# A change to a kernel

A Trainium2 kernel in raw Bass. Each change is traced through the code before it is run; then its result is given, and at the end why.

## The inputs

From the reference program:

~~~python
D_MODEL = 1024
BATCH = 1
SEQ = 512
DEPTH = 2
N_MIXERS = 2
N_A_LAYERS = (DEPTH + 1) // 2
N_B_LAYERS = DEPTH // 2
EPS = 1e-6
HG_HEADS = 6
HG_KDIM = 128
HG_VDIM = 128
HG_CHUNK = 64
HG_F = HG_HEADS * HG_KDIM
HG_V = HG_HEADS * HG_VDIM
MLA_HEADS = 6
MLA_Q_LORA = 384
MLA_KV_LORA = 256
MLA_NOPE = 128
MLA_ROPE = 64
MLA_QK = MLA_NOPE + MLA_ROPE
MLA_VDIM = 128
ROPE_THETA = 10000.0
Q_BLOCK = 128
MEM_LEN = 256
MEM_HEADS = 4
MEM_HDIM = 64
MEM_W = MEM_HEADS * MEM_HDIM
MIX_W = 768
OUT_W = MIX_W + MEM_W
HG_IN_W = 2 * HG_F + 2 * HG_V + MEM_W
MLA_IN_W = MLA_Q_LORA + MLA_KV_LORA + MLA_ROPE + MEM_W
D_FF = 2816
CONV_W = 3
DEPTH_2 = 1
CTX_LEN = 256
GRID_W = 64
W_CONV = 512
W_FNO = 512
N_FGROUPS = 4
N_HEADS = 8
HEAD_DIM = 64
W_ATTN = N_HEADS * HEAD_DIM
WIN_H = 8
WIN_W = 16
Q_BLOCK_W = 16
K_BLOCK_W = 2 * WIN_W
N_BRANCH = 3
NEG_INF = -1e30
D_IN = 4 * W_CONV + 2 * W_FNO + 4 * W_ATTN + N_BRANCH * D_MODEL
KV_LO = 4 * W_CONV + 2 * W_FNO + W_ATTN
def setup_inputs(seed=0):
    out = dict(first_inputs(seed))
    for name, value in second_inputs(seed + 1).items():
        if name != "x":
            out[name + "_2"] = value
    return out
def setup_inputs(seed=0):
    import zlib
    import numpy as np
    out = dict(_drawn_inputs(seed))
    spreads = {}
    factors = {'mix_norm_g': 3.416,
     'ffn_norm_g': 2.847,
     'mem_norm_g': 8.0,
     'mem_q_norm_g': 8.0,
     'mem_k_norm_g': 8.0,
     'conv_b': 2.941,
     'hg_lb_logits': 2.729,
     'hg_out_norm_g': 4.768,
     'mla_qa_norm_g': 8.0,
     'mla_kva_norm_g': 8.0,
     'mla_q_norm_g': 8.0,
     'mla_k_norm_g': 8.0,
     'ctx_2': 8.0,
     'c_ctx_2': 3.944,
     'norm_g_2': 5.454,
     'b_ada_2': 8.0,
     'b_in_2': 8.0,
     'b_conv_2': 64.0,
     'rpb_2': 200.0,
     'w_br_c_2': 2.769}
    for name, (base, spread) in spreads.items():
        noise = np.random.default_rng([zlib.crc32(name.encode()), seed]).standard_normal(out[name].shape)
        drawn = base * np.exp(spread * noise) if base else spread * noise
        out[name] = __import__('jax').numpy.asarray(drawn.astype(out[name].dtype))
    for name, factor in factors.items():
        out[name] = (out[name] * factor).astype(out[name].dtype)
    return out
~~~

## The kernel

This version passes the check below. Parts that the changes do not touch are left out, as marked.

~~~python
from contextlib import ExitStack
import numpy as np
import concourse.bass as bass
from concourse import mybir
from concourse.alu_op_type import AluOpType as ALU
F32, F32R, U32, I32 = mybir.dt.float32, mybir.dt.float32r, mybir.dt.uint32, mybir.dt.int32
ACT = mybir.ActivationFunctionType
AX = mybir.AxisListType.X
P, T, D, KC = 128, 512, 1024, 8
NMEM = 256
FF = 2816
FC = FF // P
HH = 6
SLOT = 2048
# ... lines 15 to 19 left out
S_M = S_Z0 + 6
S_Z0B = S_M + 4
S_O0 = S_Z0B + 7
# ... lines 23 to 70 left out
def build(nc, dr, out):
    KB = 1024
    base = 16512
    RAW, WHI, WLO, HR, XT, CONST, SCR, WORK = (base + KB * k for k in (0, 16, 32, 48, 80, 96, 106, 118))
    def at(name, off, shape, dt=F32):
        return nc.alloc_sbuf_tensor_at(name, shape, dt, offset=off)
    wraw = at("wraw", RAW, [P, 2, SLOT])
    whi = at("whi", WHI, [P, 2, SLOT], F32R)
    wlo = at("wlo", WLO, [P, 2, SLOT], F32R)
# ... lines 80 to 93 left out
    rstd4 = scr[:, 0, :]
# ... lines 95 to 130 left out
    krow = [w("krow0", 76, [P, T]), w("krow1", 80, [P, T])]
# ... lines 132 to 181 left out
    with ExitStack() as ctx:
# ... lines 183 to 185 left out
        hi_ready, lo_ready = sem("hi_ready"), sem("lo_ready")
# ... lines 187 to 221 left out
        krow_in = sem("krow_in")
# ... lines 223 to 241 left out
        def spread(x, h):
            return x.to_broadcast([P, 3 * T // (2 * h), h])
# ... lines 244 to 253 left out
        FLAT = sum(JOBS, ())
        BANKED = tuple(j for j in FLAT if j[1] < 10)
        def place(pr, k):
            return BANKED.index((pr, k))
        def taken(pr, k):
            return sum(j not in (5, 6, 8) for _, j in FLAT[:FLAT.index((pr, k)) + 1])
        def finished(pr, k):
            return sum(j not in (2, 6) for _, j in BANKED[:place(pr, k) + 1])
        def chunks(n):
            return 2 if n < 8 else (n - 8) % 4 + 1
        def ctx_part(k):
            return scr[:, 1, NMEM * (k % 2):NMEM * (k % 2) + NMEM]
        def fill_bank(m):
            return ps[:, m % 3, :]
        @block.sync
        def _(sp):
            def load_x(q):
                sp.dma_start(xtok[:, :, 256 * q:256 * q + 256],
                             dr["x"].rearrange("a (t p) d -> p (a t) d", p=P)[:, :, 256 * q:256 * q + 256]).then_inc(x_in[q], 16)
            def load(s, src):
                if s >= 2:
                    sp.wait_ge(lo_ready, s - 1)
                wd = src.shape[1]
                sp.dma_start(wraw[:, s % 2, 0:wd], src).then_inc(raw_ready[s % 2], 16)
            def load_many(s0, n, dram):
                wd = dram.shape[2]
                i0 = 0
                while s0 + i0 < 2 or (n - i0) % 2:
                    load(s0 + i0, dram[i0])
                    i0 += 1
                with sp.Fori(0, (n - i0) // 2) as i:
                    for u in range(2):
                        s = s0 + i0 + u
                        src = dram[bass.ds(2 * i + (i0 + u), 1), :, :].rearrange("a p n -> (a p) n")
                        sp.wait_ge(lo_ready, 2 * i + (s - 1))
                        sp.dma_start(wraw[:, s % 2, 0:wd], src).then_inc(raw_ready[s % 2], 16)
            load(0, dr["w0"][0])
            for q in range(4):
                load_x(q)
            load(1, dr["w0"][1])
            with sp.Fori(0, (S_O0 - 3) // 2) as i:
                for u in range(2):
                    src = dr["w0"][bass.ds(2 * i + (2 + u), 1), :, :].rearrange("a p n -> (a p) n")
                    sp.wait_ge(lo_ready, 2 * i + (1 + u))
                    sp.dma_start(wraw[:, u, :], src).then_inc(raw_ready[u], 16)
            load(S_O0 - 1, dr["w0"][S_O0 - 1])
            load_many(S_O0, dr["w0b"].shape[0], dr["w0b"])
            load_many(S_D0, dr["wd0"].shape[0], dr["wd0"])
            load_many(S_Z1, 4, dr["w1"])
            def key_rows(pr):
                sp.wait_ge(m_rs, pr + 1)
# ... lines 305 to 312 stand in the diff
                    key_rows(j // 2 - 1)
            load(S_O1, dr["w1o"][0])
            load(S_O1 + 1, dr["w1o"][1])
            key_rows(2)
            load_many(S_O1 + 2, 24, dr["w1o"][2:26])
            load_many(S_D1, dr["wd1"].shape[0], dr["wd1"])
            load_many(S_QKV, dr["w2"].shape[0], dr["w2"])
            for tt in range(4):
                sp.wait_ge((y_scd, y_sca)[tt % 2], tt // 2 + 1)
                sp.dma_start(out[0, tt * P:(tt + 1) * P, :], ytok[:, tt, :]).then_inc(out_done, 16)
            sp.wait_ge(out_done, 64)
        @block.tensor
        def _(pe):
            mm = nc.tensor.matmul
            def three(o, wsl, asl, K, moving_w=False):
                for k in range(K):
                    for n, (a, b) in enumerate(((0, 0), (0, 1), (1, 0))):
                        l, r = (wsl(a, k), asl(b, k)) if not moving_w else (asl(b, k), wsl(a, k))
                        last = mm(o, l, r, start=(k == 0 and n == 0), stop=(k == K - 1 and n == 2))
                return last
            def wv(par, cols, width=256, off=0, n=P):
                return lambda a, k: (whi, wlo)[a][:, par, k * cols + off:k * cols + off + n]
            acts = [hh, hl]
            def hv_(k0=0):
                return lambda a, k: acts[a][:, k0 + k, :]
            def first_slot(S, q, ready=split_done, act=None, order=range(8)):
                x = act or hv_()
                pe.wait_ge(lo_ready, S + 1)
                for j, k in enumerate(order):
                    pe.wait_ge(ready, q + j + 1)
                    for b in range(2):
                        o, w_ = ps[:, 2 * (S % 2) + b, :], wv(S % 2, 256, off=b * P)
                        mm(o, w_(0, k), x(0, k), start=(j == 0), stop=False)
                        mm(o, w_(0, k), x(1, k), start=False, stop=False)
                        last = mm(o, w_(1, k), x(0, k), start=False, stop=(j == 7))
                last.then_inc(used, 1)
            def raw_slot(S, nx, n, free):
                pe.wait_ge(emptied, free)
                first_slot(S, 8 * nx, nx_lo)
                norm_sum(n)
            def slot_loop(S, n, body, lead=1, q=None, early=False, raw=None):
                if raw is None:
                    pe.wait_ge(emptied, S - 1 if early else S)
                i0 = n % 2
                if raw is not None:
                    raw_slot(S, *raw)
                    pe.wait_ge(emptied, S)
                    pe.wait_ge(lo_ready, S + 2)
                    body((S + 1) % 2).then_inc(used, 1)
                    i0 = 2
                elif q is not None:
                    first_slot(S, q)
                    if not i0:
                        pe.wait_ge(lo_ready, S + 2)
                        body((S + 1) % 2).then_inc(used, 1)
                        i0 = 2
                elif i0:
                    pe.wait_ge(lo_ready, S + 1)
# ... lines 371 to 374 left out
                if m == 1:
                    for u in range(2):
                        s = S + i0 + u
                        pe.wait_ge(emptied, max(s - lead, S - 1 if early else S))
                        pe.wait_ge(lo_ready, s + 1)
                        body(s % 2).then_inc(used, 1)
                    return
                with pe.Fori(0, m) as i:
                    for u in range(2):
                        s = S + i0 + u
                        pe.wait_ge(emptied, 2 * i + (s - lead))
                        pe.wait_ge(lo_ready, 2 * i + (s + 1))
# ... lines 387 to 412 left out
            pe.wait_ge(lo_ready, 1)
# ... lines 414 to 428 left out
            def out_slots(S, q, early=False, act=None, order=range(8)):
# ... lines 430 to 437 left out
                pe.wait_ge(lo_ready, s + 1)
# ... lines 439 to 451 left out
            def out_rest(S, order, ready, q, act):
                pe.wait_ge(lo_ready, S + 2)
# ... lines 454 to 457 left out
                pe.wait_ge(lo_ready, S + 3)
                plain(S % 2, act).then_inc(used, 1)
                pe.wait_ge(emptied, S + 2)
                pe.wait_ge(lo_ready, S + 4)
# ... lines 462 to 467 left out
            def mid_slot(s):
                if s > 1:
                    pe.wait_ge(emptied, s - 1)
                pe.wait_ge(lo_ready, s + 1)
# ... lines 472 to 505 left out
            def mem_proj(l):
                def act(a, k):
                    return (mh, ml)[a][l][:, k, :]
                s = S_M + 2 * l
                pe.wait_ge(split_done, Q_MEM + 8 * l + 8)
                pe.wait_ge(emptied, s - 1)
                pe.wait_ge(lo_ready, s + 1)
# ... lines 513 to 517 left out
                pe.wait_ge(lo_ready, s + 1)
# ... lines 519 to 546 left out
            slot_loop(S_Z0B, 3, tok_major)
            pe.wait_ge(g_dve, 3)
            pe.wait_ge(emptied, S_Z0B + 3)
            for k in range(8):
# ... lines 551 to 568 left out
                s, b = S_Z0B + 3 + k // 2, k % 2
                if b == 0:
                    pe.wait_ge(emptied, s)
                    pe.wait_ge(lo_ready, s + 1)
# ... lines 573 to 652 left out
            for n in range(9):
# ... lines 654 to 662 left out
                else:
                    if n == 6:
                        pe.wait_ge(ho_u, 6)
                        pe.wait_ge(ho_sq, 6)
                        pe.wait_ge(lo_ready, S_O0 + 1)
# ... lines 668 to 685 left out
            def down_pair(S_D, layer, i):
                for n in range(2):
                    s = S_D + 2 * n
                    pe.wait_ge(emptied, 4 * i + (s - 2))
                    for hf in range(2):
                        pe.wait_ge(lo_ready, 4 * i + (s + hf + 1))
# ... lines 692 to 694 left out
                        for k in range(11):
                            for m, (a, b) in enumerate(((0, 0), (0, 1), (1, 0))):
                                last = mm(ps[:, 4 + n, :], (whi, wlo)[a][:, par, k * P:(k + 1) * P],
# ... lines 698 to 703 left out
            pe.wait_ge(lo_ready, S_Z1 + 2)
# ... lines 705 to 708 left out
            pe.wait_ge(lo_ready, S_Z1 + 3)
# ... lines 710 to 712 left out
            pe.wait_ge(lo_ready, s + 1)
# ... lines 714 to 718 left out
            def job(pr, k):
# ... lines 720 to 734 left out
                if k < 3:
                    if k == 0:
                        pe.wait_ge(lo_ready, s + 1)
# ... lines 738 to 741 left out
                elif k < 5:
                    if k == 3:
                        pe.wait_ge(lo_ready, s + 2)
# ... lines 745 to 764 left out
                elif k == 9:
                    pe.wait_ge(m_rs, pr + 1)
                    for x in range(4):
                        last = nc.tensor.transpose(ps[:, bank, x * P:(x + 1) * P], rstd4[:, x * P:(x + 1) * P], cc("ident"))
# ... lines 769 to 819 left out
            for n in range(21):
# ... lines 821 to 831 left out
                if n >= 17:
                    if n == 17:
                        pe.wait_ge(m_ev, taken(2, 11))
                        pe.wait_ge(lo_ready, S_O1 + 1)
# ... lines 836 to 876 left out
            pe.wait_ge(lo_ready, S_V + 1)
# ... lines 878 to 882 left out
            pe.wait_ge(lo_ready, S_V + 2)
# ... lines 884 to 889 left out
            for u in range(2):
                s = S_K + u
                pe.wait_ge(emptied, s - 1)
                pe.wait_ge(lo_ready, s + 1)
# ... lines 894 to 903 left out
            for s in (S_Q, S_Q + 1, S_Q + 2):
                pe.wait_ge(emptied, s - 1)
                pe.wait_ge(lo_ready, s + 1)
# ... lines 907 to 929 left out
            for n in range(17):
# ... lines 931 to 943 left out
                if n < 16:
                    s, m = W_FILL + n // 4, n // 2
                    if n % 4 == 0:
                        pe.wait_ge(lo_ready, s + 1)
# ... lines 948 to 962 left out
            pe.wait_ge(lo_ready, S_GC + 4)
            pe.wait_ge(emptied, S_GC + 3)
            plain((S_GC + 3) % 2).then_inc(used, 1)
            def branch(S, q, xh, xl):
                pe.wait_ge(split_done, q + 4)
                for s in (S, S + 1):
                    pe.wait_ge(emptied, S - 1)
                    pe.wait_ge(lo_ready, s + 1)
# ... lines 971 to 1001 left out
                        last = mm(y[:, :, c], xw[:, c, g, i * P:(i + 1) * P], dft[:, c, i, :], start=(i == 0), stop=(i == 1))
                last.then_inc(df_mm, 1)
            slot_loop(S_GF + 3, 1, plain, early=True)
            branch(S_BF, Q_BF, bhf, blf)
            def y_transposes(k):
                pe.wait_ge(yn_ready, k + 1)
                if 2 <= k < 6:
                    pe.wait_ge(y_ev, k - 1)
                bk = (4 if k < 6 else 0) + k % 2
                for tt in range(4):
                    last = nc.tensor.transpose(ps[:, bk, tt * P:(tt + 1) * P], yT[:, k, tt * P:(tt + 1) * P], cc("ident"))
                last.then_inc(y_tr, 1)
            pe.wait_ge(emptied, S_O2 - 1)
            first_slot(S_O2, Q_M2, order=Y2_ORDER)
            for s in (S_O2 + 1, S_O2 + 2):
                pe.wait_ge(emptied, s - 1)
                pe.wait_ge(lo_ready, s + 1)
                plain(s % 2).then_inc(used, 1)
                y_transposes(2 * (s - S_O2) - 2)
                y_transposes(2 * (s - S_O2) - 1)
            s = S_O2 + 3
            pe.wait_ge(emptied, s - 1)
            pe.wait_ge(lo_ready, s + 1)
            three(ps[:, 2 * (s % 2), :], wv(s % 2, 256), hv_(), 8).then_inc(half_used, 1)
            y_transposes(4)
            y_transposes(5)
            three(ps[:, 2 * (s % 2) + 1, :], wv(s % 2, 256, off=P), hv_(), 8).then_inc(used, 1)
            y_transposes(6)
            pe.wait_ge(sq_added, 8 * 5 + 7)
            pe.wait_ge(y_ev, 6)
            for tt in range(4):
                mm(ps[:, 4 + tt, 0:1], sqacc[:, tt * P:(tt + 1) * P], cc("ones", 0, 1), start=True, stop=False)
            y_transposes(7)
            pe.wait_ge(sq_ready, 8 * 5 + 8)
            for tt in range(4):
                last = mm(ps[:, 4 + tt, 0:1], tb[1][:, tt * P:(tt + 1) * P], cc("ones", 0, 1), start=False, stop=True)
            last.then_inc(sum_ready, 1)
        @block.gpsimd
        def _(pool):
            def lo(s, i=None, wd=SLOT):
                n = s + 1 if i is None else 2 * i + (s + 1)
                pool.wait_ge(hi_ready, n)
                nc.gpsimd.tensor_tensor(wlo[:, s % 2, 0:wd], wraw[:, s % 2, 0:wd], whi[:, s % 2, 0:wd].bitcast(F32),
                                        ALU.subtract).then_inc(lo_ready, 1)
            def lo_many(s0, n, wd=SLOT):
                if n % 2:
                    lo(s0, wd=wd)
                s0 += n % 2
                if n < 2:
                    return
                with pool.Fori(0, n // 2) as i:
# ... lines 1053 to 1059 stand in the diff
                h = 1 << k - 1
                for hf in range(2):
                    n = 2 * k + hf - 2
                    pool.wait_ge(lv_mm, 2 * k + hf + 1)
                    if k > 1:
                        pool.wait_ge(lv_t, n - 1)
                    left, total = pairs(hk, hf, h)[:, :, 0:h], pairs(hb, hf, h)
                    nc.gpsimd.tensor_tensor(left, left, spread(total[:, :, 2 * h - 1:2 * h], h), ALU.mult).then_inc(lv_k, 1)
                    pool.wait_ge(lv_k, n + 1)
                    nc.gpsimd.tensor_tensor(total[:, :, 2 * h - 1:2 * h], total[:, :, h - 1:h], total[:, :, 2 * h - 1:2 * h],
                                            ALU.mult).then_inc(lv_t, 1)
            lo_many(S_O0 + 1, S_D0 - S_O0 - 1)
            lo_many(S_D0, 16, DSLOT)
            lo_many(S_Z1, 4)
            lo(S_UQ, wd=1152)
            lo(S_UQ + 1, wd=1024)
            def rope(n, x, dst):
                pool.wait_ge(m_gain, n + 1)
                if n:
                    pool.wait_ge(m_sq, 5 * n - 2)
                else:
                    pool.wait_ge(rp_a, 2)
                nc.gpsimd.tensor_tensor(dst, x, cosT[:], ALU.mult).then_inc(m_rp, 1)
            def rope_add(n, dst):
                if n:
                    pool.wait_ge(m_ev, taken(n - 1, 7))
                else:
                    pool.wait_ge(rot_rd, 1)
                pool.wait_ge(m_rp, 2 * n + 1)
                nc.gpsimd.tensor_tensor(dst, dst, rtmp[:, 1, :], ALU.add).then_inc(m_rp, 1)
            rope(0, z1[:, 7, :], kr0[:])
            rope_add(0, kr0[:])
            for pr in range(3):
                rope(pr + 1, rtmp[:, 0, :], mqr[:, pr, :])
                if pr < 2:
                    lo(S_UQ + 2 * pr + 2, wd=1152)
                else:
                    lo(S_O1)
                rope_add(pr + 1, mqr[:, pr, :])
                if pr < 2:
                    lo(S_UQ + 2 * pr + 3, wd=1024)
            lo_many(S_O1 + 1, S_D1 - S_O1 - 1)
            lo_many(S_D1, 16, DSLOT)
            lo_many(S_QKV, 8)
            def bias(p):
                cb, hp = p // 4, p % 4
                off = (0, -8, -8, -16)[cb] + 16
                for e in range(2):
                    u = 2 * p + e
                    if u >= 4:
                        pool.wait_ge(w_mx, u - 3)
                    nc.gpsimd.tensor_tensor(wbm[:, u % 4, :].rearrange("p (r c) -> p r c", c=32), wbias[:, :, 2 * hp + e, off:off + 32],
                                            cc("winmask", 32 * cb, 32).unsqueeze(1).to_broadcast([P, 8, 32]),
# ... lines 1113 to 1122 left out
            lo_many(S_GC + 5, NS - S_GC - 5)
        @block.scalar
        def _(act):
# ... lines 1126 to 1134 left out
            def conv(s, i=None, step=2):
# ... lines 1136 to 1143 left out
                A(whi[:, s % 2, 0:wd], wraw[:, s % 2, 0:wd], ACT.Copy).then_inc(hi_ready, 1)
# ... lines 1145 to 1223 left out
            for l in range(2):
                conv_upto(S_M + 2 * l + 2)
                hn_sq_(H_KM + l, [(lambda: act.wait_ge(emptied, S_M + 2 * l + 1), (km0, km1)[l][:].rearrange("p a b -> p (a b)"))])
                conv_upto(S_M + 2 * l + 3)
# ... lines 1228 to 1233 left out
            for s in range(S_Z0B + 2, S_Z0B + 6):
                conv_upto(s)
            act.wait_ge(emptied, S_Z0B + 4)
# ... lines 1237 to 1239 left out
            act.wait_ge(emptied, S_Z0B + 6)
# ... lines 1241 to 1363 left out
            def hn_square(i, x):
                act.wait_ge(hn_mm, i - 1)
                A(sqbuf(i), x, ACT.Square).then_inc(hn_sq, 1)
            i0 = HN_AT[H_QM1]
            act.wait_ge(emptied, S_Z1 + 1)
            hn_square(i0, z1[:, 0, :])
            hn_square(i0 + 1, z1[:, 1, :])
            conv_upto(S_Z1 + 3)
            act.wait_ge(emptied, S_Z1 + 2)
            lat_hi(2)
            lat_hi(3)
            for j in range(2):
                hn_ln(H_QM1 + j, 1.0, cc("e64"))
            i0 = HN_AT[H_C1]
            hn_square(i0, z1[:, 2, :])
            hn_square(i0 + 1, z1[:, 3, :])
            conv_upto(S_UQ)
            act.wait_ge(emptied, S_Z1 + 3)
            lat_hi(4)
            lat_hi(5)
            hn_square(i0 + 2, z1[:, 4, :])
            hn_ln(H_C1, 1.0 / 384, cc("e1"))
            conv_upto(S_UQ + 1)
            act.wait_ge(emptied, S_Z1 + 4)
            lat_hi(6)
            A(sqk[0:64, :], z1[0:64, 7, :], ACT.Square).then_inc(krs, 1)
            hn_square(i0 + 3, z1[:, 5, :])
            hn_square(i0 + 4, z1[:, 6, :])
            hn_ln(H_C1 + 1, 1.0 / 256, cc("e1"))
            def squares_and_weights(pr, k):
                if k < 5:
                    act.wait_ge(m_ev, taken(pr, k))
                    if k == 0 and pr:
                        act.wait_ge(m_mm, finished(pr - 1, 8))
                    x = (mqn[:, 2 * pr, :], mqn[:, 2 * pr + 1, :], mqr[:, pr, :], mkn[:, 2 * pr, :], mkn[:, 2 * pr + 1, :])[k]
                    A(sqt[:, k, :], x, ACT.Square).then_inc(m_sq, 1)
                if k == 2:
                    conv_upto(S_UQ + 2 * pr + 2)
                elif k == 6:
                    conv_upto(S_UQ + 2 * pr + 3)
            def job(pr, k):
                if k in (5, 6):
                    if k == 5:
                        act.wait_ge(m_mm, finished(pr, k))
                        act.wait_ge(tok_ready, 1)
                    else:
                        act.wait_ge(used, S_UQ + 2 * pr + 2)
                    for a in range(2):
                        tt = 2 * (k - 5) + a
                        last = A(mv[:, tt, pr * 256:(pr + 1) * 256], ps[:, FB + place(pr, k) % 2, 256 * a:256 * a + 256], ACT.Copy,
                                 scale=rtok[:, tt:tt + 1])
                    last.then_inc(v_ev, 1)
                elif k == 8:
                    act.wait_ge(m_mm, finished(pr, k))
                    if pr:
                        act.wait_ge(krow_in, 32 * pr)
                    link(A(rstd4, ps[:, FB + place(pr, k) % 2, :], ACT.Ln, bias=cc("qke"), scale=cc("qks")))
                    A(rstd4, rstd4, ACT.Exp, scale=-0.5).then_inc(m_rs, 1)
            for pr, k in JOBS[0]:
                squares_and_weights(pr, k)
            for n in range(22):
                if n < 20:
                    wd = chunks(n) * P
                    act.wait_ge(g_mx, n + 1)
                    if n >= 2:
                        act.wait_ge(g_tp, 2 * n - 2)
                    elif n == 1:
                        act.wait_ge(m_rp, 1)
                        act.wait_ge(rot_mm, 1)
                    for e in range(2):
                        c = 2 * (n % 2) + e
                        q = 8 * (n // 4 - 2) + 2 * (n % 4) + e
                        A(prm[n % 2][:, e, 0:wd], ps[:, e, 0:wd], ACT.Exp, bias=nmx[:, c:c + 1], scale=rqt[:, q:q + 1] if n >= 8 else 1.0,
                          accum_out=sm[:, c:c + 1]).then_inc(g_ex, 1)
                if n in (13, 17, 21):
                    hi(oh1[:, 2 * (n // 4 - 3), :])
                if n < 20:
                    for pr, k in JOBS[n + 1]:
                        job(pr, k)
                if 1 <= n < 21:
                    nch = chunks(n - 1)
                    for e in range(2):
                        act.wait_ge(g_tp, 2 * n - 1 + e)
                        if n >= 2:
                            act.wait_ge(g_pv, n - 1)
                        A(ptm[:, e, 0:nch, :], ps[:, 4 + e, 0:nch * P].rearrange("p (c t) -> p c t", t=P), ACT.Copy).then_inc(g_pt, 1)
                if n < 20:
                    for pr, k in JOBS[n + 1]:
                        squares_and_weights(pr, k)
                if n in (5, 9):
                    hi(ohm[:, n // 4 - 1, :])
                elif n in (13, 17, 21):
                    hi(oh1[:, 2 * (n // 4 - 3) + 1, :])
                if n == 16:
                    act.wait_ge(v_ev, 6)
                    act.sem_inc(emptied, 3)
            conv_upto(S_O1 + 1)
            out_proj(S_O1, 3, "ffn1")
            rnorm(4, ps[:, 7, :], rstdn[:], 1.0 / D, cc("e1"))
            ffn_up(S_U1, 1)
            nc.scalar.preload_act_table_set("natural_log_exp_and_others")
            act.wait_ge(used, S_D1)
            act.dma_start(ctok[:], dr["ctx"].rearrange("a (t p) d -> p (a t) d", p=P)).then_inc(ctx_in, 16)
            def ctx_squares(n0):
                for n in range(n0, n0 + 2):
                    act.wait_ge(ev, 16)
                    if n:
                        act.wait_ge(msq_added, 8 + n - 1)
                    A(csq[:, n % 2, :], ctxT[:, n, :], ACT.Square).then_inc(msq_ready, 1)
            def ctx_hi(k):
                hi(ch[:, k, :], src=ctx_part(k), wd=NMEM)
# ... lines 1475 to 1592 left out
                    for m in {3: (0, 1), 5: (2, 3), 6: (4, 5), 7: (6,)}.get(k, ()):
                        y_out(m)
            rnorm(7, ps[:, 4:8, 0], rcol, 1.0 / D, cc("e1"))
            act.wait_ge(rstd_ready, 8)
            act.wait_ge(y_ev, 8)
            for tt in (1, 3):
                A(ytok[:, tt, :], ytok[:, tt, :], ACT.Copy, scale=rcol[:, tt:tt + 1]).then_inc(y_sca, 1)
        @block.vector
        def _(dve):
            V = nc.vector
            TT, TS, STT = V.tensor_tensor, V.tensor_scalar, V.scalar_tensor_tensor
            link = Chain(dve, ch_dve)
            state = {"q": 0, "pend": None}
            def flush():
                if state["pend"] is None:
                    return
                q, src, dh, dl = state["pend"]
                dve.wait_ge(thi_ready, q + 1)
                TT(dl, src, dh.bitcast(F32), ALU.subtract).then_inc(split_done, 1)
                state["pend"] = None
            def split(emit, dh, dl, src=None, wd=T):
                q = state["q"]
                t = (src if src is not None else tb[q % 2])[:, 0:wd]
                if q >= 2:
                    dve.wait_ge(split_done, q - 1)
                emit(t).then_inc(t_ready, 1)
                state["q"] += 1
                flush()
                state["pend"] = (q, t, dh, dl)
            def add_sq(n, k):
                i = 8 * n + k
                dve.wait_ge(sq_ready, i + 1)
                if k == 7:
                    dve.wait_ge(sq_added, i)
                    dve.sem_inc(sq_added, 1)
                elif k:
                    dve.wait_ge(sq_added, i)
                    TT(sqacc, sqacc, tb[k % 2], ALU.add).then_inc(sq_added, 1)
                else:
                    V.tensor_copy(sqacc, tb[k % 2]).then_inc(sq_added, 1)
            def add_msq(buf, n, k):
                i = 8 * n + k
                dve.wait_ge(msq_ready, i + 1)
                if k:
                    dve.wait_ge(msq_added, i)
                    TT(buf[:, 2, :], buf[:, 2, :], buf[:, k % 2, :], ALU.add).then_inc(msq_added, 1)
                else:
                    V.tensor_copy(buf[:, 2, :], buf[:, k % 2, :]).then_inc(msq_added, 1)
            def lo_x(nx, g, k):
                dve.wait_ge(nx_hi, 8 * nx + k + 1)
                STT(out=hl[:, k, :], in0=xT[:, k, :], scalar=vv(g, k), in1=hh[:, k, :].bitcast(F32),
# ... lines 1644 to 1650 stand in the diff
                if n == 1:
                    lo_w(0)
                if n >= 1:
                    lo_x(0, "mix0", n - 1)
            lo_x(0, "mix0", 7)
            lo_w(1)
            for n in range(8):
                add_sq(0, n)
            def empty(s):
                dve.wait_ge(used, s + 1)
            def bank(s, b):
                return ps[:, 2 * (s % 2) + b, :]
            def copy(dst, src):
                return TS(dst, src, 1.0, None, ALU.mult)
            def hn_apply(r, ops):
                dve.wait_ge(hn_rstd, r + 1)
                for n, (dst, src, g) in enumerate(ops):
                    ins = STT(out=dst, in0=src, scalar=g, in1=rst(r), op0=ALU.mult, op1=ALU.mult)
                ins.then_inc(hn_done, 1)
            def take_z0(s):
                j = s - S_Z0 if s < S_M else s - S_Z0B + 6
                empty(s)
                if 6 <= j < 9:
                    for q in range(2):
                        for a in range(2):
                            last = TS(hv[:, 2 * q + a, (j - 6) * 256:(j - 5) * 256], bank(s, q)[:, 256 * a:256 * a + 256],
                                      rtok[:, 2 * q + a:2 * q + a + 1], None, ALU.mult)
                else:
                    dst, n = (hq, 0) if j < 3 else (hk, 6) if j < 6 else (qm0, 18) if j < 10 else (hgate, 20)
                    for b in range(2):
                        last = TT(dst[:, 2 * j + b - n, :], bank(s, b) if j < 6 else ps[:, 6 + b, :], rstdn[:], ALU.mult)
                last.then_inc(emptied, 1)
            def ada_rows(r):
                dve.wait_ge(ada_used, 2 * r + 2)
                V.tensor_copy(arow[:, 2 * r:2 * r + 2, :].rearrange("p a b -> p (a b)"), ps[:, 6 + r % 2, :]).then_inc(ada_row, 1)
            def ada_groups(i, b0, n):
                dve.wait_ge(ada_t, i + 1)
                V.tensor_reduce(mod[:, 8 * b0:8 * b0 + 8 * n].rearrange("p (n c) -> p n c", c=2),
                                ps[:, 4:4 + n, :].rearrange("p b (n g r) -> p (b n) r g", g=4, r=32)[:, :, 0:2, :],
                                AX, ALU.add).then_inc(ada_sum, 1)
            dve.wait_ge(rstd_ready, 1)
            take_z0(0)
            for n in range(4):
                dve.wait_ge(tr, 8 + n + 1)
                V.tensor_copy(memT[:, 2 * n:2 * n + 2, :].rearrange("p a b -> p (a b)"), ps[:, 5 - n % 2, :]).then_inc(ev, 1)
            ada_rows(0)
            for k in range(8):
                add_msq(msq, 0, k)
            take_z0(1)
            take_z0(2)
            ada_rows(1)
            ada_rows(2)
            take_z0(3)
            ada_rows(3)
            take_z0(4)
            ada_rows(4)
            ada_rows(5)
# ... lines 1708 to 1715 stand in the diff
            ada_groups(0, 2, 4)
            def take_mem(l):
# ... lines 1718 to 1725 stand in the diff
            dve.wait_ge(ada_sum, 2)
            link(TT(mod.rearrange("p (n c) -> p n c", c=2), mod.rearrange("p (n c) -> p n c", c=2),
                    vv("bada", 0, 24).unsqueeze(2).to_broadcast([P, 24, 2]), ALU.add))
            TS(gsc, mod[:, 16:32], 1.0, None, ALU.add).then_inc(mod_ready, 1)
            dve.wait_ge(mod_ready, 1)
            link(TT(gsc.rearrange("p (n c) -> p n c", c=2), gsc.rearrange("p (n c) -> p n c", c=2),
                    vv("ng2", 0, 8).unsqueeze(2).to_broadcast([P, 8, 2]), ALU.mult))
            take_mem(1)
            for l in range(2):
                kk = (km0, km1)[l][:].rearrange("p a b -> p (a b)")
                hn_apply(H_KM + l, [(kk, kk, vv(f"mk{l}"))])
            l3 = vv("lb", 0, 18).rearrange("p (r h) -> p r h", h=HH)
            mxl, e3, sl = lbx[:, 18:24], lbx[:, 0:18].rearrange("p (r h) -> p r h", h=HH), lbt
            link(TT(mxl, l3[:, 0, :], l3[:, 1, :], ALU.max))
            link(TT(mxl, mxl, l3[:, 2, :], ALU.max))
            TT(e3, l3, mxl.unsqueeze(1).to_broadcast([P, 3, HH]), ALU.subtract).then_inc(g_dve, 1)
            take_z0(S_Z0B)
            dve.wait_ge(g_act, 1)
            link(TT(sl, e3[:, 0, :], e3[:, 1, :], ALU.add))
            link(TT(sl, sl, e3[:, 2, :], ALU.add))
            link(V.reciprocal(sl, sl))
            link(TT(lbt, e3[:, 0, :], sl, ALU.mult))
            link(TS(oml, lbt, -1.0, 1.0, ALU.mult, ALU.add))
            dve.wait_ge(g_act, 2)
            for h in range(HH):
                last = TS(hb[:, h, :], hk[:, h, :], oml[:, h:h + 1], lbt[:, h:h + 1], ALU.mult, ALU.add)
            last.then_inc(g_dve, 1)
            dve.wait_ge(g_dve, 2)
            TS(hk[:], hb[:], -1.0, 1.0, ALU.mult, ALU.add).then_inc(g_dve, 1)
            take_z0(S_Z0B + 1)
            take_z0(S_Z0B + 2)
            SC = float(P) ** -0.5
            dve.wait_ge(g_act, 3)
            for k in range(8):
                for hf in range(2):
                    dve.wait_ge(lv_mm, 2 * k + hf + 1)
                    if k == 0:
                        for h in range(3 * hf, 3 * hf + 3):
                            last = STT(out=hA[:, h, :].rearrange("p (c t) -> p c t", t=P), in0=ps[:, h, :].rearrange("p (c t) -> p c t", t=P),
                                       scalar=SC, in1=cc("ident").unsqueeze(1).to_broadcast([P, 4, P]), op0=ALU.mult, op1=ALU.mult)
                        last.then_inc(lv_cp, 1)
                        q = hq[:, 3 * hf:3 * hf + 3, :]
                        STT(out=q, in0=q, scalar=SC, in1=hb[:, 3 * hf:3 * hf + 3, :], op0=ALU.mult, op1=ALU.mult).then_inc(lv_q, 1)
                        continue
                    h = 1 << k - 1
                    if k > 1:
                        dve.wait_ge(lv_t, 2 * k + hf - 3)
                    right = pairs(hq, hf, h)[:, :, h:2 * h]
                    TT(right, right, spread(pairs(hb, hf, h)[:, :, h - 1:h], h), ALU.mult).then_inc(lv_q, 1)
                    n, l = 64 // h, 7 - k
                    msk = cc("lvl", 64 * l, 64).bitcast(U32).rearrange("p (g t) -> p g t", t=h)
                    src = ps[:, 3 * hf:3 * hf + 3, :].rearrange("p a t -> p (a t)").rearrange("p (c g t) -> p c g t", c=12, t=2 * h)[:, :, :, h:2 * h]
                    dst = hA[:, 3 * hf:3 * hf + 3, :].rearrange("p a t -> p (a t)").rearrange("p (c g t) -> p c g t", c=12, t=2 * h)[:, :, :, h:2 * h]
                    V.copy_predicated(dst, msk.unsqueeze(1).to_broadcast([P, 12, n, h]), src).then_inc(lv_cp, 1)
                if k % 2:
                    take_z0(S_Z0B + 3 + k // 2)
                if k in (2, 4, 6):
                    s = S_Z0B + 4 + k // 2
                    dve.wait_ge(hi_ready, s + 1)
                    TT(wlo[:, s % 2, :], wraw[:, s % 2, :], whi[:, s % 2, :].bitcast(F32), ALU.subtract).then_inc(lo_ready, 1)
# ... lines 1786 to 1818 left out
            def low(k, bank_, n):
                dve.wait_ge(y_hi, n + 1)
                TT(ol0[:, k, :], ps[:, bank_, :], oh0[:, k, :].bitcast(F32), ALU.subtract).then_inc(y_lo, 1)
# ... lines 1822 to 1862 left out
            def round_slot(s):
# ... lines 1864 to 1866 left out
                V.tensor_copy(whi[:, s % 2, :], wraw[:, s % 2, :]).then_inc(hi_ready, 1)
# ... lines 1868 to 1896 left out
            def ffn_up(S, layer):
# ... lines 1898 to 1900 left out
                with dve.Fori(0, 11) as i:
                    for u in range(2):
# ... lines 1903 to 1926 left out
                        TT(gl[:].rearrange("p c t -> p (c t)")[:, sl_], a,
                           gh[:].rearrange("p c t -> p (c t)")[:, sl_].bitcast(F32), ALU.subtract).then_inc(f_lo, 1)
            def ffn_down(S, n, nx=None, g=None, between={}):
                def use(k):
                    if g:
                        lo_x(nx, g, k)
                    add_sq(n, k)
                dve.wait_ge(f_lo, 22 * (n // 2))
                for k in range(8):
                    empty(S + 2 * k + 1)
                    x = xT[:, k, :]
                    TT(x, x, ps[:, 4 + k % 2, :], ALU.add).then_inc(emptied, 2)
                    if k:
                        use(k - 1)
                    if k in between:
                        between[k]()
                use(7)
                round_slot(S + 17)
            ffn_up(S_U0, 0)
            ffn_down(S_D0, 2, 2, "mix1")
            dve.wait_ge(pos_in, 16)
            link(V.tensor_copy(rtmp[:, 0, :], posi[:]))
            ang = rtmp[:, 0, :]
            link(TS(ang, ang, cc("inv"), None, ALU.mult))
            for j in range(2):
                n_, r_ = rtmp[:, 1, :], posf[:, j, :]
                link(TS(n_, ang, 1.0 / TWO_PI, 0.25 * j, ALU.mult, ALU.add))
                link(TS(n_, n_, MAGIC, -MAGIC, ALU.add, ALU.add))
                link(STT(out=r_, in0=n_, scalar=-C1, in1=ang, op0=ALU.mult, op1=ALU.add))
                link(STT(out=r_, in0=n_, scalar=-C2, in1=r_, op0=ALU.mult, op1=ALU.add))
                link(STT(out=r_, in0=n_, scalar=-C3, in1=r_, op0=ALU.mult, op1=ALU.add))
                if j:
                    link(TS(r_, r_, float(np.pi / 2), None, ALU.add))
                TS(r_, r_, 3.1415925, -3.1415925, ALU.min, ALU.max).then_inc(rp_d, 1)
            def lat_lo(c):
                dve.wait_ge(nl_hi, c - 1)
                STT(out=ll[:, c - 2, :], in0=z1[:, c, :], scalar=vv("qa", c - 2) if c < 5 else vv("kva", c - 5),
                    in1=lh[:, c - 2, :].bitcast(F32), op0=ALU.mult, op1=ALU.subtract).then_inc(nl_lo, 1)
            dve.wait_ge(rstd_ready, 4)
            for s in range(S_Z1, S_UQ):
                empty(s)
                for b in range(2):
                    last = TT(z1[:, 2 * (s - S_Z1) + b, :], bank(s, b), rstdn[:], ALU.mult)
                last.then_inc(emptied, 1)
                for c in ((), (2, 3), (4, 5), (6,))[s - S_Z1]:
                    lat_lo(c)
                if s == S_Z1 + 1:
                    for j in range(2):
                        hn_apply(H_QM1 + j, [(z1[:, j, :], z1[:, j, :], vv("mq1"))])
            def job(pr, k):
                if k in (5, 6, 8):
                    return
                b = krow[k - 10][:] if k >= 10 else ps[:, FB + place(pr, k) % 2, :]
                if k >= 10:
                    dve.wait_ge(krow_in, 32 * pr + 32)
                elif k == 2:
                    dve.wait_ge(used, S_UQ + 2 * pr + 1)
                else:
                    dve.wait_ge(m_mm, finished(pr, k))
                if k < 2:
                    TT(mqn[:, 2 * pr + k, :], b, rstd, ALU.mult).then_inc(m_ev, 1)
                elif k == 2:
                    TT(mqr[:, pr, :], b, rstd, ALU.mult).then_inc(m_ev, 1)
                    dve.wait_ge(m_ev, taken(pr, k))
                    if pr:
                        dve.wait_ge(m_rp, 2 * pr + 2)
                    TS(rtmp[:, 0, :], mqr[:, pr, :], vv("qnr"), None, ALU.mult).then_inc(m_gain, 1)
                    dve.sem_inc(emptied, 1)
                elif k < 5:
                    TT(mkn[:, 2 * pr + k - 3, :], b, rstd2[:], ALU.mult).then_inc(m_ev, 1)
                elif k == 7:
                    dve.wait_ge(m_rp, 2 * pr + 2)
                    TT(rtmp[:, 1, :], b, sinT[:], ALU.mult).then_inc(m_ev, 1)
                elif k == 9:
                    q = 8 * pr
                    V.tensor_copy(rqt[:, q:q + 8].rearrange("p (i e) -> p i e", e=2),
                                  b.rearrange("p (i g t) -> p i g t", i=4, t=32)[:, :, 0:2, 0]).then_inc(m_ev, 1)
                else:
                    e = k - 10
                    h, rows = 2 * pr + e, slice(64 * e, 64 * e + 64)
                    STT(out=mkn[:, h, :], in0=mkn[:, h, :], scalar=qkn, in1=b, op0=ALU.mult, op1=ALU.mult)
                    TT(mkr[rows, pr, :], kr0[rows, :], b[rows, :], ALU.mult).then_inc(m_ev, 1)
            def norm(n):
                wd, c = chunks(n) * P, 2 * (n % 2)
                dve.wait_ge(g_ex, 2 * n + 2)
                link(V.reciprocal(rc[:, c:c + 2], sm[:, c:c + 2]))
                for e in range(2):
                    x = prm[n % 2][:, e, 0:wd]
                    TS(x, x, rc[:, c + e:c + e + 1], None, ALU.mult).then_inc(g_pn, 1)
            def take_head(h):
                split(lambda t: copy(t, ps[:, 6 + h % 2, :]), oh1[:, h, :], ol1[:, h, :])
            dve.wait_ge(hn_rstd, H_C1 + 1)
            job(0, 0)
            job(0, 1)
            dve.wait_ge(krs, 1)
            TS(z1[:, 7, :], z1[:, 7, :], vv("knr"), None, ALU.mult).then_inc(m_gain, 1)
            job(0, 2)
            V.tensor_copy(identr[:], cc("ident"))
            V.tensor_copy(causalr[:], cc("causal"))
            link(TT(qkn, vv("qnn"), vv("knn"), ALU.mult))
            dve.wait_ge(rot_mm, 1)
            dve.wait_ge(rp_a, 2)
            TT(rtmp[:, 1, :], ps[:, 6, :], sinT[:], ALU.mult).then_inc(rot_rd, 1)
            for n in range(20):
                wd, c = chunks(n) * P, 2 * (n % 2)
                dve.wait_ge(g_sc, n + 1)
                if n < 8:
                    V.tensor_reduce(nmx[:, c:c + 2], ps[:, 0:2, 0:wd], AX, ALU.max, negate=True).then_inc(g_mx, 1)
                else:
# ... lines 2036 to 2216 left out
            link(TT(xw[:, 1], xc[:, 0], xc[:, 2], ALU.subtract))
            TT(xc[:, 0], xc[:, 1], xc[:, 3], ALU.add)
            link(TT(xc[:, 2], xc[:, 1], xc[:, 3], ALU.subtract))
            TT(xw[:, 2], xw[:, 0], xc[:, 0], ALU.subtract)
            TT(xw[:, 3, :, re], xw[:, 1, :, re], xc[:, 2, :, im], ALU.subtract)
# ... lines 2222 to 2224 left out
            link(TT(xw[:, 1, :, im], xw[:, 1, :, im], xc[:, 2, :, re], ALU.subtract))
# ... lines 2226 to 2386 left out
~~~

## The check

Each version is built for the chip and then run in the instruction-level simulator with its race detector on. The run must end, and the outputs must be finite and agree with the reference within bounds. A version can fail by a data race, a semaphore race, a deadlock, NaN or inf, wrong values, a read of memory that it has not written, or a refusal by the build. The simulator fills memory that was never written with NaN and refuses most reads of bytes that still belong to an earlier tile.

## Change 1, to the kernel above

~~~diff
--- before.py
+++ after.py
@@ -305,8 +305,8 @@
                 if pr:
                     sp.wait_ge(m_ev, taken(pr - 1, 11))
                 for e in range(2):
-                    row = rstd4[64 + 32 * e:65 + 32 * e, :].unsqueeze(1).to_broadcast([1, P, T])
-                    sp.dma_start(krow[e][:], row).then_inc(krow_in, 16)
+                    rows = rstd4[64 + 32 * e:96 + 32 * e, :].unsqueeze(1).to_broadcast([32, 4, T])
+                    sp.dma_start(krow[e][:].rearrange("(p a) t -> p a t", a=4), rows).then_inc(krow_in, 16)
             for j in range(6):
                 load(S_UQ + j, dr["w1"][4 + j][:, 0:(1152, 1024)[j % 2]])
                 if j in (3, 5):
@@ -1053,7 +1053,8 @@
                     for u in range(2):
                         lo(s0 + u, i, wd)
             nc.gpsimd.memset(cspad[:], 0.0).then_inc(cs_zero, 1)
-            lo_many(2, S_M + 2)
+            lo_many(2, S_M - 2)
+            pool.wait_ge(lo_ready, S_Z0B)
             for s in range(S_Z0B, S_Z0B + 5):
                 lo(s)
             for k in range(1, 8):
@@ -1644,7 +1645,7 @@
                     op0=ALU.mult, op1=ALU.subtract).then_inc(nx_lo, 1)
             def lo_w(s):
                 dve.wait_ge(hi_ready, s + 1)
-                TT(wlo[:, s, :], wraw[:, s, :], whi[:, s, :].bitcast(F32), ALU.subtract).then_inc(lo_ready, 1)
+                TT(wlo[:, s % 2, :], wraw[:, s % 2, :], whi[:, s % 2, :].bitcast(F32), ALU.subtract).then_inc(lo_ready, 1)
             for n in range(8):
                 dve.wait_ge(tr, n + 1)
                 V.tensor_copy(xT[:, n, :], ps[:, 4 + n % 2, :]).then_inc(ev, 1)
@@ -1708,8 +1709,12 @@
             dve.wait_ge(rstd_ready, 2)
             for l in range(2):
                 for k in range(8):
+                    if l == 1 and k == 2:
+                        dve.wait_ge(lo_ready, S_M)
+                        lo_w(S_M)
                     if l == 1 and k == 4:
                         take_z0(5)
+                        lo_w(S_M + 1)
                     split(lambda t: STT(out=t, in0=memT[:, k, :], scalar=vv(f"mem{l}", k), in1=msq[:, 2, :],
                                         op0=ALU.mult, op1=ALU.mult), mh[l][:, k, :], ml[l][:, k, :], wd=NMEM)
                 flush()
@@ -1718,8 +1723,12 @@
                 s = S_M + 2 * l
                 empty(s)
                 V.tensor_copy((km0, km1)[l][:].rearrange("p a b -> p (a b)"), bank(s, 0)).then_inc(emptied, 1)
+                if l == 0:
+                    lo_w(S_M + 2)
                 empty(s + 1)
                 V.tensor_copy((vm0, vm1)[l][:].rearrange("p a b -> p (a b)"), bank(s + 1, 0)).then_inc(emptied, 1)
+                if l == 0:
+                    lo_w(S_M + 3)
             take_mem(0)
             ada_groups(1, 0, 2)
             link(V.tensor_copy(rtok, ps[:, 6, 0:4]))
~~~

### Trace

1. The hunks in order.
 - `key_rows`: the source changes from one partition broadcast 128 times to 32 partitions broadcast 4 times. The destination `krow[e]` is viewed as `(p a) t -> p a t`. `krow_in` still gets 16 per DMA.
 - Pool: `lo_many(2, S_M + 2)` becomes `lo_many(2, S_M - 2)` plus a wait of `lo_ready` for `S_Z0B`.
 - `lo_w`: the index becomes `s % 2` on `wlo`, `wraw` and `whi`.
 - Vector split loop: a wait of `lo_ready` for `S_M`, then `lo_w(S_M)` at l=1, k=2, and `lo_w(S_M + 1)` after `take_z0(5)`.
 - `take_mem(0)`: `lo_w(S_M + 2)` and `lo_w(S_M + 3)` are added.

2. Slot numbers. The first load is slot 0 and `S_Z0` is the first group, so `S_Z0`=0 is taken here. Then `S_M`=6, `S_Z0B`=10 and `S_O0`=17. The old pool call covered slots 2..9. The new one covers 2..5, as two trips of a two-slot body: n=2i+3 and 2i+4 give `hi_ready` 3, 4, 5, 6. Vector takes 6, 7, 8, 9. Pool resumes at `lo(10)`. Vector also keeps 0 and 1. Every slot has exactly one subtraction, so `lo_ready` still reaches s+1 after slot s.

3. Can increments of two engines mix at slots 5 and 6? Vector runs `dve.wait_ge(lo_ready, S_M)`, value 6, before `lo_w(6)`. Six increments are slots 0..5, all that exist before Vector adds the seventh. Pool then holds at 10, which needs slots 6..9 from Vector. Each handover is therefore ordered by the semaphore itself. A waiter for 7, 8, 9 or 10 can only be served by Vector, whose queue the Trainium skill (PSUM page) calls strict FIFO.

4. WAR on `wlo`, which the tensor engine reads.
 - `lo_w(6)` writes `wlo[:, 0]`, last read for slot 4. `take_z0(4)` stands earlier on Vector with `used` >= 5.
 - `lo_w(7)` writes parity 1, last used by slot 5. `take_z0(5)` directly before it waits `used` >= 6.
 - `lo_w(8)` follows `empty(6)`, `used` >= 7.
 - `lo_w(9)` follows `empty(7)`, `used` >= 8.
 - All four close on printed lines, without the omitted body of `conv`.

5. RAW and reuse of `wraw` and `whi`. `lo_w(s)` waits `hi_ready` >= s+1, and scalar increments that after writing `whi` from the landed `wraw`. Sync reloads parity 0 for slot 8 after `lo_ready` >= 7, which is `lo_w(6)` complete. Slot 9 waits 8, slot 10 waits 9 and slot 11 waits 10. The full 2048 columns match what the pool subtraction used. Two SBUF inputs starting in partition 0, one bitcast from F32R and an F32R output are the form Vector already used for slots 0 and 1, so the operands are legal.

6. Pool back at slot 10. `lo(10)` overwrites parity 0 after Vector's slot 8 write. `pool.wait_ge(lo_ready, S_Z0B)` includes that write. `hi_ready` >= 11 comes after scalar's conversion of slot 10, gated as in the earlier pool sequence. The later Vector subtractions for slots 12, 13 and 14 wrap at `k in (2, 4, 6)` with s=15, 16... Corrected: s = 10+4+k//2 gives 15, 16, 17. Pool covers 10..14, so the sequence is continuous and unchanged.

7. Does Vector deadlock in the split loop? At l=1, k=2 it needs pool slot 5. That needs conversion 5, which needs the tensor engine past slot 3. `mid_slot(3)` needs `emptied` >= 2, and `take_z0(0..4)` are already past, so this is reachable. It then needs conversion 6, with raw slot 6 loaded at `lo_ready` >= 5 and `used` >= 5 already met. At k=4 it needs conversion 7 after `used` 6. The remaining question is whether scalar converts 6 and 7 before blocking on `t_ready` of splits that Vector has not emitted. Those scalar lines, 1145 to 1223, are left out. No printed line puts conversion 6 or 7 too late, so no cycle follows from printed code, but this stays a residual risk.

8. `take_mem(0)` by hand. `empty(6)` is reached by `mem_proj(0)` with `lo_ready` 7, `emptied` 5 and all eight l=0 splits flushed. The copy raises `emptied` to 7. `lo_w(8)` needs `hi_ready` 9: scalar has `conv_upto(8)` before its wait for `emptied` 7, so no cycle. `empty(7)` needs slot 7, whose low part is already made. `lo_w(9)` needs `hi_ready` 10: scalar's `conv_upto(9)` follows a square that waits `emptied` 7, already given. `take_mem(1)` then has both low parts. Its slot 8 waits `emptied` 7 and `lo_ready` 9, both met. Pool is released at 10, and slot 10's conversion stands before scalar's wait for `emptied` 9. No circle.

9. `key_rows`, values. Row 64+32e was copied to all 128 partitions. Now destination partition 4p+a receives row 64+32e+p, so all 32 rows of a group must be equal. Job 9 takes `[:, :, 0:2, 0]` with t=32, one representative from each of the first two 32-row groups, which suits replicated rows. The matmul that fills them is left out. The Ln and Exp run over all 128 partitions of `rstd4`, and the later transpose reads them all, so the rows are written. Equality inside a group is supported by the layout but not proven by it.

10. `key_rows`, addressing. The destination view has steps 4R, R, 1 and counts 32, 4, 512. The Trainium skill (DMA page) warns that an SBUF-side pattern whose non-leading dimension steps whole partitions mis-addresses on the chip. Does that bite? If the view is issued as three dimensions, a=1 would land 2 KiB further in partition 4p and leave 4p+1 unwritten. Here 4R equals four times R, so the two outer dimensions are one run of 128 partitions with step R. A merge expresses the same bytes as the old destination, unlike the page's `(k p) f -> p k f`. The old call already paired a [1, 128, 512] source with a [128, 512] destination, so source and destination need not share a shape. Which form is emitted is not printed. This is the riskiest point.

11. `key_rows`, ordering. Source rows 64..127 are written before `m_rs` >= pr+1. Scalar overwrites `rstd4` only after `krow_in` >= 32*pr. Vector reads `krow` after 32*pr+32, the total of both DMAs. The reload of `krow` waits `m_ev` for `taken(pr - 1, 11)`. All four survive, because each DMA still adds 16 and covers the same destination.

12. Weighing. The subtraction handover is complete: counts, buffer reuse and both engine changes close on printed waits. The risks left are the three-dimensional `krow` destination, with equality of the 32 rows, and the unseen scalar order around conversions 6 and 7. The riskiest new access is the `krow` write, closed as far as printed by its nested steps forming one regular partition run and by `dve.wait_ge(krow_in, 32 * pr + 32)`. The forecast is a pass with moderate confidence. If it fails, unwritten `krow` partitions are the likeliest cause.

Verdict before the run: it passes the check (chance of passing: 64 in 100).

### Result

The version was refused by the build.

~~~text
AssertionError: Cannot rearrange SBTensorHandle or PSumTensorHandle across different partitions
  line 2394, in kernel: build(nc, dr, out)
  line 268, in build: @block.sync
  line 313, in _: key_rows(j // 2 - 1)
  line 309, in key_rows: sp.dma_start(krow[e][:].rearrange("(p a) t -> p a t", a=4), rows).then_inc(krow_in, 16)
~~~

## Trying a fix

The build's assertion refuses a rearrange of an SBUF tensor across partitions. Its lines 313 and 309 lead to `krow[e][:].rearrange("(p a) t -> p a t", a=4)` in `key_rows`. `krow[e]` is [128, 512], so `(p a)` splits its 128 partitions into 32 by 4 and makes `a` a later dimension that steps whole partitions. The change set this off; the earlier destination was plain `krow[e][:]`. Step 10 argued that the steps would merge, but the view is never made. A repair must name partitions through dimension 0 only and still read 32 source rows four times. Four copies per `e` into 32-partition slices do this with equal shapes, while a plain destination against [32, 4, 512] rests on unprinted shape rules. Eight DMAs per pair add 128 to `krow_in`, so both of its printed waits must follow.

~~~diff
--- before.py
+++ after.py
@@ -306,6 +306,6 @@
                     sp.wait_ge(m_ev, taken(pr - 1, 11))
                 for e in range(2):
-                    rows = rstd4[64 + 32 * e:96 + 32 * e, :].unsqueeze(1).to_broadcast([32, 4, T])
-                    sp.dma_start(krow[e][:].rearrange("(p a) t -> p a t", a=4), rows).then_inc(krow_in, 16)
+                    for a in range(4):
+                        sp.dma_start(krow[e][32 * a:32 * a + 32, :], rstd4[64 + 32 * e:96 + 32 * e, :]).then_inc(krow_in, 16)
             for j in range(6):
                 load(S_UQ + j, dr["w1"][4 + j][:, 0:(1152, 1024)[j % 2]])
@@ -1418,5 +1418,5 @@
                     act.wait_ge(m_mm, finished(pr, k))
                     if pr:
-                        act.wait_ge(krow_in, 32 * pr)
+                            act.wait_ge(krow_in, 128 * pr)
                     link(A(rstd4, ps[:, FB + place(pr, k) % 2, :], ACT.Ln, bias=cc("qke"), scale=cc("qks")))
                     A(rstd4, rstd4, ACT.Exp, scale=-0.5).then_inc(m_rs, 1)
@@ -1988,5 +1988,5 @@
                 b = krow[k - 10][:] if k >= 10 else ps[:, FB + place(pr, k) % 2, :]
                 if k >= 10:
-                    dve.wait_ge(krow_in, 32 * pr + 32)
+                    dve.wait_ge(krow_in, 128 * pr + 128)
                 elif k == 2:
                     dve.wait_ge(used, S_UQ + 2 * pr + 1)
~~~

Each copy has [32, 512] on both sides, and the slices 0, 32, 64 and 96 cover all 128 partitions. The counts become 128, 256 and 384, and the `m_ev` wait still holds the next pair back. Two risks were hidden by the refusal: the rows inside a 32-row group may differ, as the filling matmul is left out, and scalar may convert slots 6 or 7 too late for Vector's new waits. A pass is somewhat more likely than a failure. Chance of passing: 66 in 100.

The patched version passed the check.

The run confirms that plain slices build, and that the new `krow_in` counts and the changed handover of the subtractions pass the check; the patched version was not run on a chip. It does not prove the 32 rows of a group equal bit for bit, and no run tested a hunk alone. The patch cures the fault and keeps the spread source. It gives up one broadcast DMA per `e` for four plain ones. A plain `krow[e][:]` destination with the [32, 4, 512] source is untried.

## Why change 1 failed

The deciding rule comes from the message: an `SBTensorHandle` or `PSumTensorHandle` cannot be rearranged across its partitions. The builder applies it when the view is made, whatever the steps would merge into. The Trainium skill (DMA page) gives the related addressing rule: an SBUF-side pattern takes its partition from dim 0 only. Before the change the destination was the whole tensor with no rearrange, so its partitions stayed in dim 0.

On a chip. The build refuses this version, so no program exists and nothing reaches a chip.

The trace in hindsight. Step 10 went wrong. It quoted the right page rule and then assumed that the builder would accept the view and merge it. The other printed on-chip rearranges, such as the `"p a b -> p (a b)"` views, leave `p` whole and leading; those that split or merge around `p`, `"a (t p) d -> p (a t) d"` and `"a p n -> (a p) n"`, act on DRAM. Step 10 also called this view unlike `(k p) f -> p k f`, yet both place part of the partition dimension behind dim 0.

Step 12 carried the same mistake on when it called the `krow` write closed, as far as printed, by its nested steps forming one regular partition run. It ranked unwritten `krow` partitions as the likeliest cause of a failure, and its weighing did not name a refusal by the build, which comes before any run. The risks that steps 7 and 9 left open, scalar's order around conversions 6 and 7 and the equality of the 32 rows, caused no failure in the run of the patched version.

To carry over. When a change rearranges an SBUF or PSUM tensor, check that the pattern leaves the partition dimension whole and leading; a split such as `(p a) t -> p a t` can be refused at build even if its steps would merge into one regular run.
